# A change to a kernel

A Trainium2 kernel in raw Bass. Each change is traced through the code before it is run; then its result is given, and at the end why.

## The inputs

From the reference program:

~~~python
D_MODEL = 2048
BATCH = 1
SEQ = 256
DEPTH = 1
DEC_BATCH = 8
DEC_SEQ = 1
PAST_LEN = 2048
PAGE_SIZE = 128
POOL_WIDTH = D_MODEL // 2
POOL_WINDOWS = (2, 4, 8, 16)
N_POOL_GROUPS = len(POOL_WINDOWS)
POOL_GROUP = POOL_WIDTH // N_POOL_GROUPS
POOL_HIST = max(POOL_WINDOWS) - 1
CONV_WIDTH = D_MODEL // 2
CONV_K = 3
CONV_HIST = CONV_K - 1
D_FF = 4 * D_MODEL
IN_WIDTH = POOL_WIDTH + 3 * CONV_WIDTH + 2 * D_MODEL
N_ADA = 6
ALPHA = (2 * DEPTH) ** 0.25
BETA = (8 * DEPTH) ** -0.25
LN_EPS = 1e-5
kernel_name = "gated_pool_shortconv_deepnorm_adaln_step"
_drawn_inputs = setup_inputs
def setup_inputs(seed: int = 0) -> dict:
    key = jax.random.key(seed)
    ks = jax.random.split(key, 32)
    f32 = jnp.float32
    def nrm(k, shape, s):
        return jax.random.normal(k, shape, f32) * s
    d = {}
    d["x_prompt"] = nrm(ks[0], (BATCH, SEQ, D_MODEL), 1.0)
    d["x_sample"] = nrm(ks[1], (DEC_BATCH, DEC_SEQ, D_MODEL), 1.0)
    d["state_pool"] = nrm(ks[2], (DEPTH, DEC_BATCH, POOL_HIST, POOL_WIDTH), 1.0)
    d["state_conv"] = nrm(ks[3], (DEPTH, DEC_BATCH, CONV_HIST, CONV_WIDTH), 1.0)
    d["c_prompt"] = nrm(ks[4], (BATCH, D_MODEL), 1.0)
    d["c_sample"] = nrm(ks[5], (DEC_BATCH, D_MODEL), 1.0)
    d["w_ada"] = nrm(ks[6], (DEPTH, D_MODEL, N_ADA * D_MODEL), 0.3 * D_MODEL ** -0.5)
    d["b_ada"] = nrm(ks[7], (DEPTH, N_ADA * D_MODEL), 0.02)
    d["w_in"] = nrm(ks[8], (DEPTH, D_MODEL, IN_WIDTH), D_MODEL ** -0.5)
    d["pool_grp_w"] = nrm(ks[9], (DEPTH, N_POOL_GROUPS, POOL_GROUP, POOL_GROUP), POOL_GROUP ** -0.5)
    d["pool_scale"] = 1.0 + nrm(ks[10], (DEPTH, POOL_WIDTH), 0.1)
    d["conv_w"] = nrm(ks[11], (DEPTH, CONV_K, CONV_WIDTH), CONV_K ** -0.5)
    d["w_pool_up"] = nrm(ks[12], (DEPTH, POOL_WIDTH, D_MODEL), POOL_WIDTH ** -0.5)
    d["w_conv_up"] = nrm(ks[13], (DEPTH, CONV_WIDTH, D_MODEL), CONV_WIDTH ** -0.5)
    d["w_o"] = nrm(ks[14], (DEPTH, D_MODEL, D_MODEL), BETA * D_MODEL ** -0.5)
    d["ln1_g"] = 1.0 + nrm(ks[15], (DEPTH, D_MODEL), 0.05)
    d["ln1_b"] = nrm(ks[16], (DEPTH, D_MODEL), 0.02)
    d["w_ff1"] = nrm(ks[17], (DEPTH, D_MODEL, D_FF), D_MODEL ** -0.5)
    d["b_ff1"] = nrm(ks[18], (DEPTH, D_FF), 0.02)
    d["w_ff2"] = nrm(ks[19], (DEPTH, D_FF, D_MODEL), BETA * D_FF ** -0.5)
    d["b_ff2"] = nrm(ks[20], (DEPTH, D_MODEL), 0.02)
    d["ln2_g"] = 1.0 + nrm(ks[21], (DEPTH, D_MODEL), 0.05)
    d["ln2_b"] = nrm(ks[22], (DEPTH, D_MODEL), 0.02)
    return d
def setup_inputs(seed=0):
    import zlib
    import numpy as np
    out = dict(_drawn_inputs(seed))
    spreads = {}
    factors = {'pool_scale': 7.652, 'ln1_b': 2.88, 'b_ff1': 8.0, 'b_ff2': 8.0, 'ln2_b': 2.831}
    for name, (base, spread) in spreads.items():
        noise = np.random.default_rng([zlib.crc32(name.encode()), seed]).standard_normal(out[name].shape)
        drawn = base * np.exp(spread * noise) if base else spread * noise
        out[name] = __import__('jax').numpy.asarray(drawn.astype(out[name].dtype))
    for name, factor in factors.items():
        out[name] = (out[name] * factor).astype(out[name].dtype)
    return out
~~~

## The kernel

This version passes the check below. Parts that the changes do not touch are left out, as marked.

~~~python
from contextlib import ExitStack
import concourse.bass as bass
from concourse import mybir
F32 = mybir.dt.float32
F32R = mybir.dt.float32r
ALU = mybir.AluOpType
ACT = mybir.ActivationFunctionType
ds = bass.ds
P = 128
D = 2048
PROMPT = 256
NS = 8
TOK = PROMPT + NS
SEQS = 1 + NS
NT = D // P
PT = NT // 2
POOL_W = (2, 4, 8, 16)
HIST = max(POOL_W) - 1
CH = 2
TAPS = 3
# ... lines 21 to 23 left out
KC = 4
UC = 512
MT = UC // P
US = KC * UC
RAW = 4
HL = 2
BANKS = 4
AR = 2
ADA_UNITS = D // P // KC
# ... lines 33 to 35 left out
HW = 2 * UC
# ... lines 37 to 42 left out
T_UP = T_GRP + PT
# ... lines 44 to 50 left out
G_LAST = 7
G_UP = 9
G_MIX = 10
G_WO = 11
G_ALL = 12
V_BFF1, V_PSCALE, V_CONV, V_G1, V_B1 = 0, 64, 72, 96, 112
# ... lines 57 to 65 stand in the diff
C_AT = (GROUP - 1) * SEQS
GAP_ADA = 12
GAP_HELD = 4
GAP_FIRST, GAP_NEXT = 2, (4, 3, 3)
U2_ALL = KC + 3
LN_D = 3 + MT
C_ID, C_SEL = 0, 128
C_FIX = C_SEL + GROUP * SEQS
C_HIST = C_FIX + 64
C_ALL = C_HIST + 4 * NS
# ... lines 76 to 79 left out
def build_layer(nc, a, o):
    with ExitStack() as ctx:
        def sb(name, shape, dt=F32):
            return ctx.enter_context(nc.sbuf_tensor(name, shape, dt))
        def overlay(name, shape, dt, offset):
            return nc.alloc_sbuf_tensor_at(name, shape, dt, offset=offset)
        def here():
            return nc.sbuf_base + (-nc.sbuf_base) % 32
        def sem(name):
            return ctx.enter_context(nc.semaphore(name))
# ... lines 90 to 95 left out
        X = sb("X", [P, NT, TOK])
# ... lines 97 to 103 left out
        PB = sb("PB", [P, 2 * NT, TOK])
        H = overlay("H", [P, 2 * NT, TOK], F32R, at_p)
        at_g = here()
        G = sb("G", [P, 2 * NT, TOK])
        Gr = overlay("Gr", [P, 2 * NT, TOK], F32R, at_g)
        vec = sb("vec", [P, V_ALL])
# ... lines 110 to 112 left out
        ada_row = sb("ada_row", [P, UC])
        cst = sb("cst", [P, C_ALL])
        hist_sum = sb("hist_sum", [P, PT, NS])
        hist_conv = sb("hist_conv", [P, PT, NS * CH])
# ... lines 117 to 119 left out
        ident = cst[:, C_ID:C_ID + P]
        hist = Uf[:, 24:32, :].rearrange("p t n -> p (t n)")
        x_rows = Uf[:, 8:24, :].rearrange("p t n -> p (t n)")[:, 0:2 * D].rearrange("p (k n) -> p k n", k=2)
        x_sample = overlay("x_sample", [P, D], F32, at_w + US * 4)[0:NS, :]
# ... lines 124 to 126 left out
        first_ada = [[eight_tiles(PB, 8 * u) for u in range(ADA_UNITS)],
                     [slots[:, 0], slots[:, 1], eight_tiles(G, 16), eight_tiles(G, 24)]]
        zs = PB[:, 28:32, :].rearrange("p t n -> p (t n)")
        vs = PB[:, 4:8, :].rearrange("p t n -> p (t n)")
        ones = hist_conv[:, :, :].rearrange("p t s -> p (t s)")
        rstd, off = G[:, NT + 8, :], G[:, NT + 9, :]
        seq_tmp = G[:, 2 * NT - 1, 0:NT * SEQS].rearrange("p (t s) -> p t s", t=NT)
        res_bias = G[:, NT + 10, 0:NT * SEQS].rearrange("p (t s) -> p t s", t=NT)
        res_scale = G[:, NT + 10, NT * SEQS:NT * SEQS + NT]
        alpha_b = G[:, NT + 10, NT * (SEQS + 1):NT * (SEQS + 1) + NT]
        row_f = [ada_raw[0:3, i, :] for i in range(AR)]
        row_r = [overlay(f"row_r{i}", [P, US], F32R, at_ada + i * US * 4)[0:3, :] for i in range(AR)]
        row_hi = overlay("row_hi", [P, UC], F32R, at_row)[0:3, :]
        table_d, stat_d, stat_nd, stat_nl = (mask[0:3, i:i + 1] for i in range(4))
        off_hi, off_r, std_hi, std_r = (Gr[0:3, NT + i, 0:PROMPT] for i in (4, 6, 11, 15))
        off_t, std_t = G[0:3, NT + 5, 0:PROMPT], G[0:3, NT + 13, 0:PROMPT]
        y_rows = G[:, NT + 7, 0:NS * NT]
        std_rec = G[:, NT + 7, NS * NT:NS * NT + NS]
        pair, sum_x = Uf[:, 8:10, :], Uf[:, 10:12, :]
        early_sum, last_sum, off_sq, guess, var = (Uf[:, 16 + i, :] for i in range(5))
        banks = ctx.enter_context(nc.psum_tensor("main", [P, BANKS, 512], F32))
        bank = [banks[:, i, :] for i in range(BANKS)]
        ps_ada = ctx.enter_context(nc.psum_tensor("ps_ada", [P, 512], F32))
        ps_adat = ctx.enter_context(nc.psum_tensor("ps_adat", [P, 512], F32))
        ps_a = ctx.enter_context(nc.psum_tensor("ps_a", [P, 512], F32))
        ps_b = ctx.enter_context(nc.psum_tensor("ps_b", [P, 512], F32))
        raw_landed = [sem(f"raw_landed{i}") for i in range(RAW)]
        ada_landed = [sem(f"ada_landed{i}") for i in range(AR)]
        first_landed = [sem(f"first_landed{i}") for i in range(2 * ADA_UNITS)]
        gap_landed = [sem(f"gap_landed{i}") for i in range(GAP_ADA)]
        c_landed, x_landed, rest_landed, vec_landed, hist_landed = (
            sem("c_landed"), sem("x_landed"), sem("rest_landed"), sem("vec_landed"), sem("hist_landed"))
        hi_ready = sem("hi_ready")
        half_landed, half_hi, lo_pieces = sem("half_landed"), sem("half_hi"), sem("lo_pieces")
        u_samples, u_hi_ready = sem("u_samples"), sem("u_hi_ready")
        unit_split = sem("unit_split")
        first_rows = sem("first_rows")
        part_done = sem("part_done")
        psum_free = sem("psum_free")
        ada_used = sem("ada_used")
        row_copied = sem("row_copied")
        adat_ready = sem("adat_ready")
# ... lines 169 to 175 stand in the diff
        z_ready, proj_ready = sem("z_ready"), sem("proj_ready")
        state_psum, state_staged = sem("state_psum"), sem("state_staged")
        gates_ready, sig_ready, x_scaled = sem("gates_ready"), sem("sig_ready"), sem("x_scaled")
        pooled_ready, yp_ready, yc_ready, mixed_ready = (
            sem("pooled_ready"), sem("yp_ready"), sem("yc_ready"), sem("mixed_ready"))
        avg_ready, ln_in, ln_mean, ln_d, ln_sq, ln_sums, ln_moment, ln_var, ln_std, ln_norm = (
            sem("avg_ready"), sem("ln_in"), sem("ln_mean"), sem("ln_d"), sem("ln_sq"), sem("ln_sums"),
            sem("ln_moment"), sem("ln_var"), sem("ln_std"), sem("ln_norm"))
        u2_coef, u2_hi_ready, u2_ready, res_ready, sum_zeroed = (
            sem("u2_coef"), sem("u2_hi_ready"), sem("u2_ready"), sem("res_ready"), sem("sum_zeroed"))
        r_ready, h_hi_ready, h_ready = sem("r_ready"), sem("h_hi_ready"), sem("h_ready")
        y_tiles, y_psum, y_by_act, y_by_dve = sem("y_tiles"), sem("y_psum"), sem("y_by_act"), sem("y_by_dve")
        mask_ready, rows_landed, rows_ready = sem("mask_ready"), sem("rows_landed"), sem("rows_ready")
        off_ready, off_parts, off_rows, std_part, std_rows = (
            sem("off_ready"), sem("off_parts"), sem("off_rows"), sem("std_part"), sem("std_rows"))
# ... lines 191 to 196 stand in the diff
            rows(a[n][0]) for n in ("w_ada", "w_in", "w_pool_up", "w_conv_up", "w_o", "w_ff1", "w_ff2"))
        w_grp = a["pool_grp_w"][0].rearrange("g (c p) n -> g p c n", p=P)
        ada_u = slots
        w_half = a["w_in"][0].rearrange("(h c p) n -> h p c n", c=2, p=P)
        gap_slot = [ada_u[:, 0], ada_u[:, 1], eight_tiles(Uf, 0), eight_tiles(PB, 8),
                    eight_tiles(PB, 16), eight_tiles(PB, 24), eight_tiles(PB, 0)]
        gap_slot += [gap_slot[k] for k in (0, 1, 3, 4, 5)]
        gap_after = {7: 0, 8: 1, 9: 3, 10: 4, 11: 5}
        x_bank = [ps_a, ps_b]
        y_bank = bank + [ps_a[:, :], ps_adat[:, :], ps_b[:, :], ps_ada[:, :]]
# ... lines 207 to 223 left out
        def gap_used(k):
            return AR + (A_WO - 2) * ADA_UNITS + k + 1
# ... lines 226 to 229 left out
        def half_cols(n):
            return slice(n % HU * HW, n % HU * HW + HW)
# ... lines 232 to 235 left out
        def _(sp):
            def load_main(s, n, src, size=US):
                sp.wait_ge(unit_split, slot_free(n))
                chunks = size // src.shape[-1]
                dst = raw[:, s, 0:size].rearrange("p (c n) -> p c n", c=chunks)
                sp.dma_start(dst, src).then_inc(raw_landed[s], 16)
            def load_ada(b, u, col):
                s = u % AR
                sp.wait_ge(ada_used, slot_free(ADA_UNITS * (b - 2) + u))
                sp.dma_start(ada_u[:, s], w_ada[u][:, :, ds(col, UC)]).then_inc(ada_landed[s], 16)
# ... lines 246 to 248 left out
            def load_first(b, u):
                for h, tile in enumerate((SH1, SC1)):
                    col = (tile + 2 * b) * P
                    sp.dma_start(first_ada[b][u][:, :, h * 2 * P:(h + 1) * 2 * P],
                                 w_ada[u][:, :, col:col + 2 * P]).then_inc(first_landed[ADA_UNITS * b + u], 16)
            def load_in(n):
                if n < 2 * HU:
                    load_main(n % RAW, n, w_half[n // HU][:, :, half_cols(n)])
                else:
# ... lines 258 to 272 stand in the diff
            sp.wait_ge(c_t_psum, 1)
            for u in range(ADA_UNITS - 1):
                load_first(1, u)
                load_in(3 + u)
            load_first(1, ADA_UNITS - 1)
# ... lines 278 to 280 left out
            for t in range(2):
                sp.dma_start(x_rows[:, t, UC:D], xp[t][:, UC:D]).then_inc(rest_landed, 16)
# ... lines 283 to 293 left out
            with sp.Fori(1, 3) as q:
                with sp.Fori(0, 4) as i:
                    n0 = sp.snap(q * 16 + i * 4)
                    for j in range(4):
                        load_main(j, n0 + j, w_in[ds(q, 1)][0][:, :, ds((i * 4 + j) * UC, UC)])
                        if j % AR:
                            load_pair(q * 4 + i, j, (i * 16 + q * 4 + 4) * P)
            for i, tile in enumerate(LATE_TILES):
                for j in range(4):
                    load_main(j, i * 4 + 48 + j, w_in[3][:, :, (i * 4 + j) * UC:(i * 4 + j + 1) * UC])
# ... lines 304 to 307 left out
            def load_up(n, with_ada):
                for j in range(4):
                    load_main(j, n * 4 + U_UP + j, (w_pu if j < 2 else w_cu)[j % 2][:, :, ds(n * UC, UC)])
                    if with_ada and j % AR:
                        load_pair(n + A_UP, j, (n * NT + GA1) * P)
            def load_wo(n):
                for j in range(4):
                    load_main(j, n * 4 + U_WO + j, w_o[j][:, :, ds(n * UC, UC)])
                    if n < len(MIX_TILES) and j % AR:
                        load_pair(n + A_MIX, j, MIX_TILES[n] * P)
            def load_gap(k):
                if k in gap_after:
                    sp.wait_ge(ada_used, gap_used(gap_after[k]))
                elif k < 2:
                    sp.wait_ge(ada_used, gap_used(-1))
                elif k < GAP_HELD:
                    sp.wait_ge(part_done, done(U_WO - 1))
                else:
                    sp.wait_ge(part_done, done(U_FF - 1))
                col = (GA2 + 4 + k // ADA_UNITS * 4) * P
                sp.dma_start(gap_slot[k], w_ada[k % ADA_UNITS][:, :, col:col + UC]).then_inc(gap_landed[k], 16)
            def load_ff1(q, i, j):
                load_main(j, q * 32 + i * 4 + U_FF + j, w_ff1[j][:, :, ds((q * 4 + i) * UC, UC)])
            def load_ff2(q):
                with sp.Fori(0, 4) as i:
                    for j in range(4):
                        load_main(j, q * 32 + i * 4 + U_FF + 16 + j,
                                  w_ff2[ds(q * 4 + j, 1)][0][:, :, ds(i * UC, UC)])
            with sp.Fori(0, 3) as n:
# ... lines 337 to 355 left out
            sp.wait_ge(ada_used, gap_used(GAP_ADA - 1))
            for i, name in enumerate(("ln2_g", "ln2_b")):
                for r in range(3):
                    sp.dma_start(ada_raw[r:r + 1, i, :], a[name]).then_inc(rows_landed, 16)
            with sp.Fori(2, 4) as i:
# ... lines 361 to 363 left out
            with sp.Fori(1, 4) as q:
                with sp.Fori(0, 4) as i:
# ... lines 366 to 369 left out
            for k, (t, c) in enumerate(y_part):
                cols = slice(c * UC, (c + 1) * UC)
                wait_y_copied(sp, k)
                sp.dma_start(yp[t][:, cols], raw[:, t, cols]).then_inc(y_out, 16)
                if k == 5:
                    sp.wait_ge(ys_copied, 1)
                    sp.dma_start(o["y_sample"].rearrange("s o (t f) -> (s o t) f", f=P),
                                 raw[:, 2, 0:P]).then_inc(y_out, 16)
            sp.wait_ge(y_out, 9 * 16)
# ... lines 379 to 384 stand in the diff
                           a["state_conv"][0].rearrange("s h n -> (s h) n")).then_inc(hist_landed, 16)
# ... lines 386 to 392 stand in the diff
                     src[:, first:PT, 0:PROMPT - step], ALU.add)
                g_cp(dst[:, first:PT, 0:step], src[:, first:PT, 0:step])
                pool.drain()
            window(A8, z8, 0, 1)
            window(B8, A8, 2, 2)
# ... lines 398 to 400 left out
            for g, s in enumerate(sums):
                two = slice(2 * g, 2 * g + 2)
                fix = cst[:, C_FIX + 16 * g:C_FIX + 16 * g + 16].unsqueeze(1).to_broadcast([P, 2, 16])
                g_tt(s[:, :, 0:16], s[:, :, 0:16], fix, ALU.mult)
                g_tt(s[:, :, PROMPT:TOK], PB[:, two, PROMPT:TOK], hist_sum[:, two, :], ALU.add)
            pool.drain()
            for g, s in enumerate(sums):
                g_ts(A8[:, 2 * g:2 * g + 2, :], s, 1.0 / POOL_W[g], None, ALU.mult)
            pool.drain()
            g_tt(A8, A8, z8, ALU.subtract)
            pool.drain()
            g_cp(U[:, POOL_HI:POOL_HI + PT, :], A8)
            pool.drain()
            g_tt(U[:, POOL_LO:POOL_LO + PT, :], A8, U[:, POOL_HI:POOL_HI + PT, :].bitcast(F32),
# ... lines 415 to 417 left out
            pool.dma_start(o["new_conv_sample"][0][:, 0:CH - 1, :],
                           a["state_conv"][0][:, 1:CH, :]).then_inc(state_out, 16)
            pool.wait_ge(state_staged, 4)
            for dst, src in ((o["new_pool_prompt"][0][0], zs[0:HIST]),
                             (o["new_pool_sample"][0][:, HIST - 1, :], zs[HIST:HIST + NS]),
                             (o["new_conv_prompt"][0][0], vs[V_AT:V_AT + CH]),
                             (o["new_conv_sample"][0][:, CH - 1, :], vs[V_AT + CH:V_AT + CH + NS])):
                pool.dma_start(dst, src[:, 0:PT * P]).then_inc(stage_out, 16)
# ... lines 426 to 429 left out
            def per_seq(col):
                return vec[:, col:col + NT].unsqueeze(2).to_broadcast([P, NT, SEQS])
# ... lines 432 to 434 left out
            g_tt(seq_tmp, sc2, per_seq(V_B1), ALU.mult)
# ... lines 436 to 442 left out
            g_tt(res_bias, ga2, per_seq(V_BFF2), ALU.mult)
            pool.drain()
            g_tt(res_bias, res_bias, alpha_b.unsqueeze(2).to_broadcast([P, NT, SEQS]), ALU.add)
            pool.drain()
            for t in range(NT):
                g_ts(X[:, t, 0:PROMPT], G[:, t, 0:PROMPT], res_scale[:, t:t + 1], res_bias[:, t, 0:1],
                     ALU.mult, ALU.add)
            xs = X[:, :, PROMPT:TOK]
            g_tt(xs, G[:, 0:NT, PROMPT:TOK], res_scale.unsqueeze(2).to_broadcast([P, NT, NS]), ALU.mult)
            pool.drain()
            g_tt(xs, xs, res_bias[:, :, 1:SEQS], ALU.add)
# ... lines 454 to 460 left out
            for i in range(AR):
                for c in range(4):
                    cols = slice(c * UC, (c + 1) * UC)
                    g_cp(row_hi, row_f[i][:, cols])
                    g_ts(row_f[i][:, cols], row_f[i][:, cols], cst[0:3, C_ID + 1:C_ID + 2], None, ALU.mult)
                    pool.drain()
                    g_ts(row_hi, row_hi.bitcast(F32), table_d, None, ALU.mult)
                    pool.drain()
                    r = g_tt(row_r[i][:, cols], row_f[i][:, cols], row_hi.bitcast(F32), ALU.add)
                    pool.drain()
            r.then_inc(rows_ready, 1)
            g_s = G[:, 0:NT, PROMPT:TOK]
            pool.wait_ge(off_ready, 1)
            g_tt(g_s, g_s, off[:, PROMPT:TOK].unsqueeze(1).to_broadcast([P, NT, NS]), ALU.subtract)
            pool.drain()
            g_tt(g_s, g_s, vec[:, V_G2:V_G2 + NT].unsqueeze(2).to_broadcast([P, NT, NS]), ALU.mult)
            pool.wait_ge(std_inv, 1)
            pool.drain()
            g_tt(g_s, g_s, std_rec.unsqueeze(1).to_broadcast([P, NT, NS]), ALU.mult)
            pool.drain()
            g_tt(y_rows.rearrange("p (s t) -> p t s", t=NT), g_s,
                 vec[:, V_B2:V_B2 + NT].unsqueeze(2).to_broadcast([P, NT, NS]), ALU.add).then_inc(ys_ready, 1)
        @block.scalar
        def _(act):
            def hi_part(s, nth, n, size=US):
# ... lines 486 to 499 stand in the diff
                else:
                    act.wait_ge(ada_used, (b - 1) * ADA_UNITS + AR)
                if isinstance(b, int) and b == 0:
                    act.wait_ge(vec_psum, 1)
# ... lines 504 to 517 stand in the diff
                for t in (2 * h, 2 * h + 1):
                    nc.scalar.activation(Uf[:, KC + t, 0:PROMPT], X[:, t, 0:PROMPT], ACT.Identity,
                                         bias=ada[:, SH1 + t, 0:1], scale=ada[:, SC1 + t, 0:1])
                act.drain()
                act.wait_ge(u_samples, h + 1)
# ... lines 523 to 529 stand in the diff
            nc.scalar.activation(half_of(w_hi, 0), half_of(raw, 0), ACT.Copy).then_inc(half_hi, 1)
            half_u(0)
            act.wait_ge(raw_landed[0], landed(0))
# ... lines 533 to 538 stand in the diff
                    half_u(1)
                if 8 <= n < 14:
                    copy_x((2 * n - 12, 2 * n - 11))
                if n == 12:
                    copy_row(2, 3)
            with act.Fori(1, 3) as q:
# ... lines 545 to 553 left out
            nc.scalar.mul(X[:, :, :], X[:, :, :], ALPHA).then_inc(x_scaled, 1)
# ... lines 555 to 559 left out
            def sigmoid(t, n, count):
                act.wait_ge(gates_ready, count)
                return nc.scalar.activation(G[:, t:t + n, :], G[:, t:t + n, :], ACT.Sigmoid)
# ... lines 563 to 572 left out
            for rows_, stage in ((slice(0, HIST + NS), zs), (slice(V_AT, V_AT + CH + NS), vs)):
                nc.scalar.copy(stage[rows_, 0:512], ps_a[rows_, :]).then_inc(state_staged, 1)
                nc.scalar.copy(stage[rows_, 512:1024], ps_b[rows_, :]).then_inc(state_staged, 1)
# ... lines 576 to 596 left out
            def last_squares(l):
                act.wait_ge(u2_coef, 1)
                nc.scalar.activation(hist_sum[:, 0, 0:1], ones[:, 0:1], ACT.Sqrt)
                for t in range(NT - MT, NT):
                    act.wait_ge(ln_d, LN_D * l + 3 + t - (NT - MT) + 1)
                    nc.scalar.activation(G[:, NT + t, :], G[:, t, :], ACT.Square).then_inc(ln_sq, 1)
                    if l:
                        scale_y(t)
            def scale_y(t):
                nc.scalar.activation(X[:, t, 0:PROMPT], G[:, t, 0:PROMPT], ACT.Identity,
                                     scale=vec[:, V_G2 + t:V_G2 + t + 1]).then_inc(y_tiles, 1)
# ... lines 608 to 631 left out
            for t in range(KC):
# ... lines 633 to 635 left out
                nc.scalar.copy(U[:, t, :], Uf[:, KC + t, :]).then_inc(u2_hi_ready, 1)
            for c in range(1, 4):
# ... lines 638 to 643 left out
                nc.scalar.copy(U[:, 8 * c:8 * c + 4, :], Uf[:, 8 * c + 4:8 * c + 8, :]).then_inc(u2_hi_ready, 1)
            def square(b, i):
# ... lines 646 to 649 left out
                nc.scalar.copy(H[:, 4 * i:4 * i + 4, :], r).then_inc(h_hi_ready, 1)
# ... lines 651 to 677 left out
            nc.scalar.activation(std_t, rstd[0:3, 0:PROMPT], ACT.Identity,
                                 scale=cst[0:3, C_ID + 2:C_ID + 3]).then_inc(std_part, 1)
            act.wait_ge(col_ready, 1)
            for k in by_act:
# ... lines 682 to 685 left out
                if k == 4:
                    act.wait_ge(ys_psum, 1)
                    nc.scalar.copy(raw[:, 2, 0:P], bank[0][:, 0:P]).then_inc(ys_copied, 1)
        @block.vector
        def _(dve):
            tt, ts, stt, cp = (nc.vector.tensor_tensor, nc.vector.tensor_scalar,
# ... lines 692 to 696 left out
            def take_ada(g, *tiles):
                dve.wait_ge(adat_ready, g + 1)
                w = len(tiles) * SEQS
                src = ps_adat[:, 0:MT * w].rearrange("p (t s) -> p t s", t=MT)
                for k, tile in enumerate(tiles):
                    at = w - SEQS * (k + 1)
                    bias = vec[:, ds(tile + V_BADA, MT)].unsqueeze(2).to_broadcast([P, MT, SEQS])
                    r = tt(ada[:, ds(tile, MT), :], src[:, :, at:at + SEQS], bias, ALU.add)
                r.then_inc(ada_ready, 1)
            def split(hi, lo, value):
                dve.drain()
                cp(hi, value)
                dve.drain()
                return tt(lo, value, hi.bitcast(F32), ALU.subtract)
            def make_u(q):
                dve.drain()
                for k in range(KC):
                    t = q * KC + k
                    ts(Uf[:, ds(q * 8 + KC + k, 1), 0:PROMPT], X[:, ds(t, 1), 0:PROMPT],
                       ada[:, ds(t + SC1, 1), 0:1].rearrange("p a b -> p (a b)"),
                       ada[:, ds(t + SH1, 1), 0:1].rearrange("p a b -> p (a b)"), ALU.mult, ALU.add)
# ... lines 718 to 720 left out
                tt(s, X[:, ds(t, KC), PROMPT:TOK], ada[:, ds(t + SC1, KC), 1:SEQS], ALU.mult)
                dve.drain()
                tt(s, s, ada[:, ds(t + SH1, KC), 1:SEQS], ALU.add)
# ... lines 724 to 730 left out
            cp(c_t[:, :, C_AT:C_AT + SEQS], ps_adat[:, 0:NT * SEQS].rearrange("p (t s) -> p t s", t=NT)).then_inc(c_t_ready, 1)
            unit_row = [cst[:, C_ID + i:C_ID + i + 1] for i in range(3)]
            tt(mask[:, 0:1], unit_row[0], unit_row[2], ALU.add)
            tt(mask[:, 1:2], unit_row[0], unit_row[1], ALU.add)
            dve.drain()
            tt(mask[:, 0:1], mask[:, 0:1], unit_row[1], ALU.subtract)
            tt(mask[:, 1:2], mask[:, 1:2], unit_row[2], ALU.subtract)
            ts(mask[:, 3:4], unit_row[2], -1.0, None, ALU.mult)
# ... lines 739 to 759 stand in the diff
                else:
                    dve.wait_ge(hi_ready, n + 1)
                if n < 2 * HU:
                    cols = slice(p * 2 * P, (p + 1) * 2 * P)
                    lo, r, hi = (w.rearrange("p (c n) -> p c n", c=2)[:, :, cols]
                                 for w in (w_lo[:, n % HL, :], raw[:, n % RAW, :], w_hi[:, n % HL, :]))
                else:
                    cols = slice(p * P, (p + 1) * P)
# ... lines 768 to 772 left out
            def take_half(h):
                dve.wait_ge(adat_ready, h + 1)
                src = ps_adat[:, 0:MT * SEQS].rearrange("p (t s) -> p t s", t=MT)
                for k, tile in enumerate((SH1 + 2 * h, SC1 + 2 * h)):
                    bias = vec[:, V_BADA + tile:V_BADA + tile + 2].unsqueeze(2).to_broadcast([P, 2, SEQS])
# ... lines 778 to 783 stand in the diff
                dve.drain()
                tt(s2, s2, ada[:, SH1 + 2 * h:SH1 + 2 * h + 2, 1:SEQS], ALU.add).then_inc(u_samples, 1)
            def lo_half_u(h):
# ... lines 787 to 793 stand in the diff
            lo_half_u(0)
            lo_piece(0, 2)
            def half_block(n):
                if n == HU - 1:
                    take_half(1)
                for p in range(PAIRS):
                    t = n % HU * 8 + 2 * p
                    dst = PB[:, t:t + 2, :] if t < 32 else G[:, t - 32:t - 30, :]
                    src = banks[:, p % 2 * 2:p % 2 * 2 + 2, 0:TOK]
                    dve.wait_ge(part_done, done(n, p))
                    if n < HU:
                        cp(dst, src).then_inc(psum_free, 1)
                    else:
                        tt(dst, src, dst, ALU.add).then_inc(psum_free, 1)
                    if p == 0:
                        lo_piece(n, PAIRS - 1)
                    else:
                        lo_piece(n + 1, p - 1)
                    if n == HU - 1 and p == 1:
                        lo_half_u(1)
# ... lines 814 to 819 stand in the diff
                    tt(v, v, y, ALU.mult)
                    dve.drain()
                if at == 9:
                    for t in range(PT):
                        w = V_CONV + 2 * PT + t
                        ts(y[:, t, :], v[:, t, :], vec[:, w:w + 1], None, ALU.mult)
                    dve.drain()
                if at in (10, 11):
                    k = 11 - at
                    back = TAPS - 1 - k
                    for t in range(PT):
                        w = V_CONV + PT * k + t
                        stt(y[:, t, back:PROMPT], v[:, t, 0:PROMPT - back], vec[:, w:w + 1],
# ... lines 833 to 839 stand in the diff
                    dve.drain().then_inc(proj_ready, 1)
                    dve.wait_ge(pooled_ready, 1)
                    cp(U[:, CONV_HI:CONV_HI + PT, :], y)
                if at == 14:
                    dve.drain()
                    tt(H[:, XC:XC + PT, :], y, U[:, CONV_HI:CONV_HI + PT, :].bitcast(F32),
                       ALU.subtract).then_inc(yc_ready, 1)
            def in_block(q, i, steady=True):
                for j in range(4):
                    last = not steady and i == 3 and j == 3
                    lo_part((j + 1) % RAW, q * 16 + 4 * i + j + 1, GW if last else US)
                    for m in range(MT):
                        t = 16 * i + 4 * j + m
                        dst = PB[:, t, :] if t < 32 else G[:, t - 32, :]
                        dve.wait_ge(part_done, done(q * 16 + 4 * i + j, m))
                        tt(dst, bank[m][:, 0:TOK], dst, ALU.add).then_inc(psum_free, 1)
# ... lines 856 to 867 left out
            dve.wait_ge(x_ready, NT)
            def first_tiles(n, tiles):
                for m in tiles:
                    dve.wait_ge(part_done, done(n, m))
                    cp(G[:, 4 * n + m - 32, :], bank[m][:, 0:TOK]).then_inc(psum_free, 1)
# ... lines 873 to 890 left out
            for g in range(4):
                dve.wait_ge(part_done, done(U_GRP + g))
                for m in range(2):
                    t = 2 * g + m
                    ts(Uf[:, POOL_LO + t, :], bank[t % BANKS][:, 0:TOK], vec[:, V_PSCALE + t:V_PSCALE + t + 1],
                       None, ALU.mult).then_inc(psum_free, 1)
# ... lines 897 to 904 left out
            def up_block(n):
                for j in range(4):
# ... lines 907 to 909 left out
                    for m in range(MT):
                        dve.wait_ge(part_done, done(n * 4 + U_UP + j, m))
                        g = G[:, ds(n * 4 + NT * (j // 2) + m, 1), :].rearrange("p a n -> p (a n)")
                        tt(g, bank[m][:, 0:TOK], g, ALU.mult).then_inc(psum_free, 1)
# ... lines 914 to 922 left out
            def add_gated(n, x0, gate):
                dve.drain()
                for m in range(MT):
# ... lines 926 to 929 left out
                    tt(small[:, m, :], bank[m][:, PROMPT:TOK], gt[:, 1:SEQS], ALU.mult).then_inc(psum_free, 1)
# ... lines 931 to 942 left out
            def early_total():
                dve.drain()
                tt(early_sum, sum_x[:, 0, :], sum_x[:, 1, :], ALU.add).then_inc(ln_in, 1)
# ... lines 946 to 948 left out
            def early_norm(l, j):
# ... lines 950 to 960 left out
                if j == 2:
# ... lines 962 to 967 left out
                    tt(G[:, NT, :], G[:, NT, :], G[:, NT + 1, :], ALU.add).then_inc(ln_sums, 1)
            def last_gated(n, gate):
                dve.drain()
                for m in range(MT):
# ... lines 972 to 975 left out
                    stt(G[:, t, 0:PROMPT], bank[m][:, 0:PROMPT], gt[:, 0:1], G[:, t, 0:PROMPT],
                        ALU.mult, ALU.add).then_inc(psum_free, 1)
                    dve.drain()
                    tt(G[:, t, PROMPT:TOK], G[:, t, PROMPT:TOK], small[:, m, :], ALU.add).then_inc(ln_d, 1)
# ... lines 980 to 983 left out
            def norm(l):
                sq = G[:, 2 * NT - MT:2 * NT, :]
                for k in (0, 2):
                    dve.wait_ge(ln_sq, LN_D * l + 3 + k + 2)
                    tt(sq[:, k, :], sq[:, k, :], sq[:, k + 1, :], ALU.add).then_inc(ln_sums, 1)
# ... lines 989 to 996 left out
                stt(var, ps_b[:, 0:TOK], EPS, off_sq, ALU.add, ALU.subtract).then_inc(ln_var, 1)
# ... lines 998 to 1106 left out
            stt(off_r, off_hi.bitcast(F32), stat_nd, off_t, ALU.mult, ALU.add).then_inc(off_rows, 1)
# ... lines 1108 to 1112 left out
            stt(std_r, std_hi.bitcast(F32), stat_d, std_t, ALU.mult, ALU.add).then_inc(std_rows, 1)
# ... lines 1114 to 1116 left out
            for k in by_dve:
                t, c = y_part[k]
                dve.wait_ge(y_psum, k + 1)
                ts(raw[:, t, c * UC:(c + 1) * UC], y_bank[k], rcol[:, t:t + 1], None, ALU.mult).then_inc(y_by_dve, 1)
        @block.tensor
        def _(pe):
# ... lines 1123 to 1149 left out
            def hist_sums():
                pe.wait_ge(hist_landed, 2 * 16)
                for t in range(PT):
                    g = C_HIST + NS * (t // 2)
                    mm(ps_b[:, NS * t:NS * (t + 1)], hist[0:NS * HIST, t * P:(t + 1) * P],
                       cst[0:NS * HIST, g:g + NS], start=True, stop=True)
            def hist_turn():
                for t in range(PT):
                    c0 = PT * NS + NS * CH * t
                    r = nc.tensor.transpose(ps_b[:, c0:c0 + NS * CH], hist[0:NS * CH, (PT + t) * P:(PT + t + 1) * P],
                                            ident[0:NS * CH, 0:NS * CH])
                r.then_inc(hist_psum, 1)
            def first_unit(b, u):
                if b and u == 0:
                    pe.wait_ge(row_copied, b)
                pe.wait_ge(first_landed[ADA_UNITS * b + u], 2 * 16)
                r = four_chunks(u, first_ada[b][u])
                if u == ADA_UNITS - 1:
# ... lines 1168 to 1170 left out
            def half_unit(n):
                h = n // HU
                pe.wait_ge(u_ready, h + 1)
                for p in range(PAIRS):
# ... lines 1175 to 1177 left out
                    for e in range(2):
                        for c in range(2):
                            r = three(bank[p % 2 * 2 + e][:, 0:TOK], w_of(n % HL, c, 2 * p + e, HW), U[:, 2 * h + c, :],
                                      U[:, KC + 2 * h + c, :], c == 0, c == 1)
                    r.then_inc(part_done, 1)
            def ada_unit(b, u, g, at, first, last):
# ... lines 1184 to 1186 left out
                four_chunks(u, ada_u[:, u % AR], at, first, last).then_inc(ada_used, 1)
            def ada_pair(b, j, g, at, first, last):
                if j % AR == 0:
                    for u in range(j, j + AR):
                        ada_unit(b, u, g, at, first, last)
            def ada_turn(g, blocks=1):
# ... lines 1193 to 1196 left out
                for m in range(MT):
                    r = mm(ps_adat[:, w * m:w * (m + 1)], ada_row[:, m * P:(m + 1) * P],
                           cst[:, C_SEL:C_SEL + w], start=True, stop=True)
                r.then_inc(adat_ready, 1)
            pe.sem_inc(part_done, HL * MT)
            pe.wait_ge(c_landed, 3 * 16)
            for t in range(NT):
                r = nc.tensor.transpose(ps_adat[:, SEQS * t:SEQS * (t + 1)], raw[0:SEQS, 3, t * P:(t + 1) * P],
# ... lines 1205 to 1245 stand in the diff
                    first_unit(1, 2)
                    first_unit(1, 3)
                if n == HU - 1:
                    ada_turn(1)
                if n >= HU - 1 and n % 2 == 0:
                    b, j = divmod(n - HU + 1, 4)
                    ada_pair(b + 2, j, 2, SEQS * (b + 1), b == 0, b == 1)
                if n == 2 * HU - 1:
                    ada_turn(2, 2)
# ... lines 1255 to 1262 stand in the diff
            for m in range(MT):
                pe.wait_ge(lo_pieces, PAIRS * n + m + 1)
                if m % 2 == 0:
                    pe.wait_ge(psum_free, pair_free(PAIRS * n + m // 2))
                for c in range(KC):
                    r = three(bank[m][:, 0:TOK], w_of(n % HL, c, m), U[:, c, :], U[:, KC + c, :], c == 0, c == KC - 1)
# ... lines 1269 to 1288 left out
            for g in range(4):
                pe.wait_ge(unit_split, split_done(U_GRP + g))
                for m in range(2):
                    t = 2 * g + m
                    pe.wait_ge(psum_free, bank_free(T_GRP + t))
                    for c in range(2):
                        k = 2 * g + c
                        r = three(bank[t % BANKS][:, 0:TOK], w_of(g % HL, c, m, 2 * P), U[:, POOL_HI + k, :],
# ... lines 1297 to 1299 left out
            for t in range(PT):
                b, cols = (ps_a, ps_b)[t // 4], slice(t % 4 * P, t % 4 * P + P)
                nc.tensor.transpose(b[0:HIST + NS, cols], PB[:, Z + t, PROMPT - HIST:TOK], ident)
                r = mm(b[V_AT:V_AT + CH + NS, cols], PB[:, CC + t, PROMPT - CH:TOK], ident, start=True, stop=True)
# ... lines 1304 to 1319 left out
            def pe_early_mean(l):
                pe.wait_ge(ln_in, 2 * l + 1)
                mm(ps_a[:, 0:TOK], ones, early_sum, start=True, stop=True).then_inc(ln_mean, 1)
# ... lines 1323 to 1341 left out
            def full_mean(l):
                pe.wait_ge(ln_d, LN_D * (l + 1))
                mm(ps_adat[:, 0:TOK], ones, G[:, NT - 1, :], start=False, stop=True).then_inc(ln_mean, 1)
# ... lines 1345 to 1362 left out
            at = gap_ada(0, GAP_FIRST)
# ... lines 1364 to 1386 left out
            at = gap_ada(at, GAP_NEXT[0])
# ... lines 1388 to 1448 left out
            nc.tensor.transpose(bank[0][:, 0:P], y_rows, ident).then_inc(ys_psum, 1)
# ... lines 1450 to 1479 left out
~~~

## The check

Each version is built for the chip and then run in the instruction-level simulator with its race detector on. The run must end, and the outputs must be finite and agree with the reference within bounds. A version can fail by a data race, a semaphore race, a deadlock, NaN or inf, wrong values, a read of memory that it has not written, or a refusal by the build. The simulator fills memory that was never written with NaN and refuses most reads of bytes that still belong to an earlier tile.

## Change 1, to the kernel above

~~~diff
--- before.py
+++ after.py
@@ -57,9 +57,11 @@
 V_BADA, V_BFF2, V_G2 = 128, 224, 240
 V_B2 = 256
 V_ALL = 272
-VECTORS = ((V_BFF1, 4 * NT, "b_ff1"), (V_PSCALE, PT, "pool_scale"), (V_CONV, TAPS * PT, "conv_w"),
-           (V_G1, NT, "ln1_g"), (V_B1, NT, "ln1_b"), (V_BADA, 6 * NT, "b_ada"),
-           (V_BFF2, NT, "b_ff2"), (V_G2, NT, "ln2_g"), (V_B2, NT, "ln2_b"))
+VECTORS = ((V_BADA, 6 * NT, "b_ada"), (V_BFF2, NT, "b_ff2"), (V_G2, NT, "ln2_g"))
+MORE_VECTORS = ((V_BFF1, 4 * NT, "b_ff1"), (V_PSCALE, PT, "pool_scale"), (V_CONV, TAPS * PT, "conv_w"),
+                (V_G1, NT, "ln1_g"), (V_B1, NT, "ln1_b"), (V_B2, NT, "ln2_b"))
+X_FIRST = 2
+V_PS, S_PS = 192, 336
 SH1, SC1, GA1, SH2, SC2, GA2 = (NT * i for i in range(6))
 LATE_TILES = (GA1 + 4, SC2 + 4, SC2 + 8, GA2)
 MIX_TILES = (SH2 + 4, SC2 + 12)
@@ -169,7 +171,8 @@
         ada_ready = sem("ada_ready")
         c_t_psum, c_t_ready = sem("c_t_psum"), sem("c_t_ready")
         vec_psum, vec_ready = sem("vec_psum"), sem("vec_ready")
-        hist_psum, hist_ready = sem("hist_psum"), sem("hist_ready")
+        hist_psum, hist_copied, hist_ready = sem("hist_psum"), sem("hist_copied"), sem("hist_ready")
+        more_vec_landed, more_x_landed = sem("more_vec_landed"), sem("more_x_landed")
         x_psum, x_ready = sem("x_psum"), sem("x_ready")
         zeroed = sem("zeroed")
         u_ready = sem("u_ready")
@@ -191,6 +194,11 @@
         col_psum, col_ready, std_inv = sem("col_psum"), sem("col_ready"), sem("std_inv")
         ys_ready, ys_psum, ys_copied = sem("ys_ready"), sem("ys_psum"), sem("ys_copied")
         state_out, stage_out, y_out = sem("state_out"), sem("stage_out"), sem("y_out")
+        more_vec = G[:, 0:2, :]
+        def vector_rows(name):
+            src = a[name][0]
+            return (src.rearrange("k (r n) -> (k r) n", n=P) if len(src.shape) == 2
+                    else src.rearrange("(r n) -> r n", n=P))
         def rows(w):
             return w.rearrange("(u c p) n -> u p c n", c=KC, p=P)
         w_ada, w_in, w_pu, w_cu, w_o, w_ff1, w_ff2 = (
@@ -258,15 +266,13 @@
                     load_main(n % RAW, n, w_in[0][:, :, n * UC:(n + 1) * UC])
             sp.dma_start(raw[0:SEQS - NS, 3, :], a["c_prompt"]).then_inc(c_landed, 16)
             sp.dma_start(raw[SEQS - NS:SEQS, 3, :], a["c_sample"]).then_inc(c_landed, 16)
-            sp.dma_start(cst[:, :], a["cst"]).then_inc(c_landed, 16)
             xp = a["x_prompt"][0].rearrange("(t p) n -> t p n", p=P)
-            sp.dma_start(x_sample, a["x_sample"][:, 0, :]).then_inc(x_landed, 16)
-            for t in range(2):
-                sp.dma_start(x_rows[:, t, 0:UC], xp[t][:, 0:UC]).then_inc(x_landed, 16)
             first = raw[:, 0, :].rearrange("p (c n) -> p c n", c=2)
             for u in range(ADA_UNITS):
                 load_first(0, u)
             sp.dma_start(first[:, :, 0:UC], w_half[0][:, :, 0:UC]).then_inc(half_landed, 16)
+            for t in range(2):
+                sp.dma_start(x_rows[:, t, X_FIRST * P:UC], xp[t][:, X_FIRST * P:UC]).then_inc(more_x_landed, 16)
             sp.dma_start(first[:, :, UC:HW], w_half[0][:, :, UC:HW]).then_inc(raw_landed[0], 16)
             load_in(1)
             load_in(2)
@@ -379,6 +385,10 @@
         @block.gpsimd
         def _(pool):
             nc.gpsimd.memset(c_t[:, :, :], 0.0).then_inc(zeroed, 1)
+            pool.wait_ge(first_landed[ADA_UNITS - 1], 2 * 16)
+            for at, n, name in MORE_VECTORS:
+                pool.dma_start(more_vec[at % (2 * P) % P:at % (2 * P) % P + n, at // (2 * P), 0:P],
+                               vector_rows(name)).then_inc(more_vec_landed, 16)
             pool.dma_start(hist[0:NS * HIST, 0:PT * P],
                            a["state_pool"][0].rearrange("s h n -> (s h) n")).then_inc(hist_landed, 16)
             pool.dma_start(hist[0:NS * CH, PT * P:2 * PT * P],
@@ -386,7 +396,13 @@
             g_tt, g_ts, g_cp = nc.gpsimd.tensor_tensor, nc.gpsimd.tensor_scalar, nc.gpsimd.tensor_copy
             z8 = PB[:, Z:Z + PT, :]
             A8, B8 = Uf[:, POOL_LO:POOL_LO + PT, :], Uf[:, WIN:WIN + PT, :]
-            pool.wait_ge(hist_ready, 1)
+            pool.wait_ge(hist_copied, 1)
+            hd = hist_conv[:, :, :].rearrange("p t (k s) -> p t k s", k=CH)
+            for k in range(CH):
+                w = vec[:, V_CONV + PT * k:V_CONV + PT * (k + 1)].unsqueeze(2).to_broadcast([P, PT, NS])
+                g_tt(hd[:, :, k], hd[:, :, k], w, ALU.mult)
+            pool.drain()
+            g_tt(hd[:, :, 0], hd[:, :, 0], hd[:, :, 1], ALU.add).then_inc(hist_ready, 1)
             pool.wait_ge(z_ready, 1)
             def window(dst, src, first, step):
                 g_tt(dst[:, first:PT, step:PROMPT], src[:, first:PT, step:PROMPT],
@@ -486,14 +502,13 @@
                 act.wait_ge(raw_landed[s], landed(nth))
                 act.wait_ge(part_done, split_slot_free(n))
                 nc.scalar.activation(w_hi[:, s % HL, 0:size], raw[:, s, 0:size], ACT.Copy).then_inc(hi_ready, 1)
-            def load_rows(at, rows_, name):
-                c, r = divmod(at, P)
-                src = a[name][0]
-                src = (src.rearrange("k (r n) -> (k r) n", n=P) if len(src.shape) == 2
-                       else src.rearrange("(r n) -> r n", n=P))
-                act.dma_start(ada_row[r:r + rows_, c * P:(c + 1) * P], src).then_inc(vec_landed, 16)
+            act.dma_start(cst[:, :], a["cst"]).then_inc(c_landed, 16)
+            act.dma_start(x_sample, a["x_sample"][:, 0, :]).then_inc(x_landed, 16)
+            xp = a["x_prompt"][0].rearrange("(t p) n -> t p n", p=P)
+            for t in range(2):
+                act.dma_start(x_rows[:, t, 0:X_FIRST * P], xp[t][:, 0:X_FIRST * P]).then_inc(x_landed, 16)
             for at, n, name in VECTORS:
-                load_rows(at, n, name)
+                act.dma_start(ada_row[at % P:at % P + n, 0:P], vector_rows(name)).then_inc(vec_landed, 16)
             def copy_row(g, b):
                 if isinstance(b, int) and b < 2:
                     act.wait_ge(first_rows, b + 1)
@@ -504,14 +519,19 @@
                 else:
                     act.wait_ge(adat_ready, g)
                 nc.scalar.copy(ada_row[:, :], ps_ada[:, :]).then_inc(row_copied, 1)
+            def copy_samples(tiles, src):
+                return nc.scalar.copy(X[:, tiles, PROMPT:TOK], src.rearrange("p (t s) -> p t s", s=NS))
             def copy_x(tiles):
                 for t in tiles:
                     act.wait_ge(x_psum, t + 1)
-                    src = bank[t] if t < KC else x_bank[t % 2]
-                    r = nc.scalar.copy(X[:, t, 0:PROMPT], src[:, 0:PROMPT])
+                    src = bank[t][:, 0:PROMPT] if t < X_FIRST else x_bank[t % 2][:, 0:PROMPT]
+                    if t in (X_FIRST, X_FIRST + 1):
+                        src = ps_a[:, (t - X_FIRST) * PROMPT:(t - X_FIRST + 1) * PROMPT]
+                    r = nc.scalar.copy(X[:, t, 0:PROMPT], src)
                     if t == 0:
-                        r = nc.scalar.copy(X[:, :, PROMPT:TOK],
-                                           src[:, PROMPT:PROMPT + NT * NS].rearrange("p (t s) -> p t s", t=NT))
+                        r = copy_samples(slice(0, X_FIRST), bank[0][:, PROMPT:PROMPT + X_FIRST * NS])
+                    if t == X_FIRST:
+                        r = copy_samples(slice(X_FIRST, NT), ps_b[:, S_PS:S_PS + (NT - X_FIRST) * NS])
                     r.then_inc(x_ready, 1)
             def half_u(h):
                 act.wait_ge(ada_ready, h + 1)
@@ -523,7 +543,7 @@
                 nc.scalar.copy(U[:, 2 * h:2 * h + 2, :], Uf[:, KC + 2 * h:KC + 2 * h + 2, :]).then_inc(u_hi_ready, 1)
             def half_of(w, h):
                 return w[:, 0, :].rearrange("p (c n) -> p c n", c=2)[:, :, h * UC:(h + 1) * UC]
-            copy_x(range(KC))
+            copy_x(range(X_FIRST))
             copy_row(0, 0)
             act.wait_ge(half_landed, 16)
             act.wait_ge(part_done, split_slot_free(0))
@@ -533,6 +553,16 @@
             nc.scalar.activation(half_of(w_hi, 1), half_of(raw, 1), ACT.Copy).then_inc(hi_ready, 1)
             for n in range(N_IN):
                 hi_part((n + 1) % RAW, (n + 1) // RAW, n + 1)
+                if n == 1:
+                    copy_x(range(X_FIRST, KC))
+                if n == 3:
+                    act.wait_ge(hist_psum, 1)
+                    nc.scalar.copy(vec[:, 0:P], ps_b[:, V_PS:V_PS + P])
+                    nc.scalar.copy(vec[:, V_B2:V_ALL], ps_b[:, V_PS + P:V_PS + P + NT])
+                    nc.scalar.copy(hist_sum[:, :, :], ps_b[:, 0:PT * NS].rearrange("p (t s) -> p t s", t=PT))
+                    nc.scalar.copy(hist_conv[:, :, :].rearrange("p t (k s) -> p t k s", k=CH),
+                                   ps_b[:, PT * NS:PT * NS * 3].rearrange("p (t s k) -> p t k s", t=PT, k=CH)
+                                   ).then_inc(hist_copied, 1)
                 if n == 5:
                     copy_row(1, 1)
                 if n == 6:
@@ -739,21 +769,12 @@
             dve.drain()
             ts(mask[:, 2:3], mask[:, 1:2], -1.0, None, ALU.mult).then_inc(mask_ready, 1)
             dve.wait_ge(vec_psum, 1)
-            cp(vec[:, :], ps_a[:, 0:V_ALL]).then_inc(vec_ready, 1)
+            cp(vec[:, P:2 * P], ps_a[:, 0:P]).then_inc(vec_ready, 1)
             dve.drain()
             for t in (SC1, SC2):
                 v = vec[:, V_BADA + t:V_BADA + t + NT]
                 ts(v, v, 1.0, None, ALU.add)
             dve.drain()
-            dve.wait_ge(hist_psum, 1)
-            cp(hist_sum[:, :, :], ps_b[:, 0:PT * NS].rearrange("p (t s) -> p t s", t=PT))
-            hc = ps_b[:, PT * NS:PT * NS * 3].rearrange("p (t s k) -> p t s k", t=PT, k=CH)
-            hd = hist_conv[:, :, :].rearrange("p t (k s) -> p t k s", k=CH)
-            for k in range(CH):
-                w = vec[:, V_CONV + PT * k:V_CONV + PT * (k + 1)].unsqueeze(2).to_broadcast([P, PT, NS])
-                tt(hd[:, :, k], hc[:, :, :, k], w, ALU.mult)
-            dve.drain()
-            tt(hd[:, :, 0], hd[:, :, 0], hd[:, :, 1], ALU.add).then_inc(hist_ready, 1)
             def lo_piece(n, p):
                 if n == 0 and p < 2:
                     dve.wait_ge(half_hi, 1)
@@ -778,6 +799,7 @@
                     r = tt(ada[:, tile:tile + 2, :], src[:, 2 * k:2 * k + 2, :], bias, ALU.add)
                 r.then_inc(ada_ready, 1)
                 dve.drain()
+                dve.wait_ge(x_ready, X_FIRST * (h + 1))
                 x2 = slice(2 * h, 2 * h + 2)
                 s2 = Uf[:, KC + 2 * h:KC + 2 * h + 2, PROMPT:TOK]
                 tt(s2, X[:, x2, PROMPT:TOK], ada[:, SC1 + 2 * h:SC1 + 2 * h + 2, 1:SEQS], ALU.mult)
@@ -787,7 +809,7 @@
                 dve.wait_ge(u_hi_ready, h + 1)
                 lo = slice(KC + 2 * h, KC + 2 * h + 2)
                 tt(U[:, lo, :], Uf[:, lo, :], U[:, 2 * h:2 * h + 2, :].bitcast(F32), ALU.subtract).then_inc(u_ready, 1)
-            dve.wait_ge(x_ready, KC)
+            dve.wait_ge(x_ready, X_FIRST)
             lo_piece(0, 0)
             lo_piece(0, 1)
             take_half(0)
@@ -814,6 +836,7 @@
             def conv_step(at):
                 v, y = PB[:, CC:CC + PT, :], PB[:, XC:XC + PT, :]
                 if at == 3:
+                    dve.wait_ge(hist_ready, 1)
                     dve.drain().then_inc(z_ready, 1)
                 if at == 8:
                     dve.drain()
@@ -833,7 +856,7 @@
                             y[:, t, back:PROMPT], ALU.mult, ALU.add)
                     dve.drain()
                 if at == 12:
-                    tt(y[:, :, PROMPT:TOK], y[:, :, PROMPT:TOK], hd[:, :, 0], ALU.add)
+                    tt(y[:, :, PROMPT:TOK], y[:, :, PROMPT:TOK], hist_conv[:, :, 0:NS], ALU.add)
                     dve.drain()
                     tt(y, y, PB[:, BC:BC + PT, :], ALU.mult)
                 if at == 13:
@@ -1205,41 +1228,49 @@
                                         ident[0:SEQS, 0:SEQS])
             r.then_inc(c_t_psum, 1)
             pe.wait_ge(c_t_ready, 1)
-            pe.wait_ge(x_landed, 3 * 16)
-            for t in range(NT):
-                c0 = PROMPT + NS * t
-                nc.tensor.transpose(bank[0][:, c0:c0 + NS], x_sample[:, t * P:(t + 1) * P], ident[0:NS, 0:NS])
             def turn_x(tiles):
                 for t in tiles:
                     if t >= KC + 2:
                         pe.wait_ge(x_ready, t - 1)
-                    b = bank[t] if t < KC else x_bank[t % 2]
+                    b = bank[t] if t < X_FIRST else x_bank[t % 2]
+                    if t in (X_FIRST, X_FIRST + 1):
+                        b = ps_a[:, (t - X_FIRST) * PROMPT:(t - X_FIRST + 1) * PROMPT]
                     for k in range(2):
                         r = nc.tensor.transpose(b[:, k * P:(k + 1) * P], x_rows[:, k, t * P:(t + 1) * P], ident)
                     r.then_inc(x_psum, 1)
             def warm(count):
                 for k in range(count):
                     nc.tensor.transpose(bank[3][:, 0:P], ident, ident)
-            turn_x(range(KC))
+            def turn_samples(tiles, dst):
+                for t in tiles:
+                    c0 = NS * (t - tiles[0])
+                    nc.tensor.transpose(dst[:, c0:c0 + NS], x_sample[:, t * P:(t + 1) * P], ident[0:NS, 0:NS])
             first_unit(0, 0)
+            pe.wait_ge(x_landed, 3 * 16)
+            turn_samples(range(X_FIRST), bank[0][:, PROMPT:TOK + NS])
+            turn_x(range(X_FIRST))
             pe.wait_ge(vec_landed, len(VECTORS) * 16)
-            nc.tensor.transpose(ps_a[:, 0:P], ada_row[:, 0:P], ident)
-            nc.tensor.transpose(ps_a[:, P:2 * P], ada_row[:, P:2 * P], ident)
-            nc.tensor.transpose(ps_a[:, 2 * P:V_ALL], ada_row[0:V_ALL - 2 * P, 2 * P:3 * P],
-                                ident[0:NT, 0:NT]).then_inc(vec_psum, 1)
+            nc.tensor.transpose(ps_a[:, 0:P], ada_row[:, 0:P], ident).then_inc(vec_psum, 1)
             first_unit(0, 1)
-            hist_sums()
-            hist_turn()
-            pe.wait_ge(x_ready, KC)
-            warm(4)
+            warm(6)
             first_unit(0, 2)
-            warm(5)
+            warm(6)
             first_unit(0, 3)
             warm(5)
             ada_turn(0)
-            warm(24)
+            pe.wait_ge(more_x_landed, 2 * 16)
+            pe.wait_ge(vec_ready, 1)
+            turn_samples(range(X_FIRST, NT), ps_b[:, S_PS:512])
+            turn_x(range(X_FIRST, KC))
+            warm(12)
             for n in range(2 * HU):
                 if n == 3:
+                    pe.wait_ge(x_ready, KC)
+                    pe.wait_ge(more_vec_landed, len(MORE_VECTORS) * 16)
+                    nc.tensor.transpose(ps_b[:, V_PS:V_PS + P], more_vec[:, 0, 0:P], ident)
+                    nc.tensor.transpose(ps_b[:, V_PS + P:V_PS + P + NT], more_vec[0:NT, 1, 0:P], ident[0:NT, 0:NT])
+                    hist_sums()
+                    hist_turn()
                     first_unit(1, 0)
                     first_unit(1, 1)
                 if n == 5:
@@ -1255,8 +1286,8 @@
                 half_unit(n)
                 if n == HU:
                     pe.wait_ge(rest_landed, 2 * 16)
-                    pe.wait_ge(vec_ready, 1)
-                    pe.wait_ge(hist_ready, 1)
+                    pe.wait_ge(x_ready, KC)
+                    pe.wait_ge(hist_copied, 1)
                 if HU <= n < HU + 6:
                     turn_x((2 * n - 10, 2 * n - 9))
             n = 2 * HU
~~~

### Trace

1. The hunks in order.
 - Constants: `VECTORS` shrinks to three names, `MORE_VECTORS` holds six; `X_FIRST = 2`, `V_PS = 192`, `S_PS = 336`.
 - Semaphores `hist_copied`, `more_vec_landed`, `more_x_landed`; the view `more_vec = G[:, 0:2, :]`.
 - SP: drops the `cst`, `x_sample` and first x loads; adds `x_rows` columns 256:512 after `load_first(0, u)`.
 - Pool: loads `more_vec` and scales the conv history.
 - ACT: loads `cst`, `x_sample`, `x_rows` columns 0:256 and the vectors; copies x as tiles 0-1, then 2-3 at n == 1; copies vectors and history at n == 3.
 - DVE: copies only `vec[:, P:2 * P]`, loses the history work, waits on `x_ready` per half and on `hist_ready` at step 3.
 - PE: splits the sample transposes into 2 tiles early and 14 after `ada_turn(0)`; vectors and history move to n == 3.

2. Vector rows. `b_ada` goes to rows 0:96, `b_ff2` to 96:112, `ln2_g` to 112:128, so all 128 rows of `ada_row[:, 0:P]` are written, and the transpose gives vec 128:256. In `MORE_VECTORS`, rows 0:64, 64:72, 72:96, 96:112 and 112:128 fill tile 0; `V_B2 = 256` gives 256 % 256 % 128 = 0 and tile 1, rows 0:16. The second transpose reads exactly `more_vec[0:NT, 1, 0:P]`. Every byte read is written.

3. Does anything overwrite `G[:, 0:2]` first? 8192 input columns over HW = 1024 give HU = 8. `half_block(n)` writes tile t = 8n + 2p, so G tile 0 is first written at n = 4, after `part_done` of unit 4. PE reads `more_vec` before `half_unit(3)`. Closed.

4. Layout of ps_b. History sums 0:64, conv history 64:192, vectors 192:320 and 320:336, samples 336:448. No overlap. The samples must be copied before PE writes the bank at n == 3: `pe.wait_ge(x_ready, KC)` stands there, and the increment for tile 2 hangs on the sample copy. Before tile 5 reuses ps_b at n == HU, PE waits for `hist_copied`.

5. Bank ps_a now holds both tiles 2 and 3. Can ACT read tile 2 while PE writes tile 3? The Trainium skill's page "PSUM — Partial Sum Buffer" says that two engines on one bank and quadrant collide even at disjoint columns. `copy_x(range(X_FIRST, KC))` follows `hi_part` of unit 2, which reuses slot 0 of `w_hi`; `pe.sem_inc(part_done, HL * MT)` credits two free slots, so unit 2 needs unit 0 finished. `half_unit(0)` comes after `turn_x(range(X_FIRST, KC))` in PE order. The earlier DVE read of ps_a is closed by `pe.wait_ge(vec_ready, 1)`.

6. X reads. For h = 0, DVE waits `x_ready` 2 before `take_half(0)`, whose `ada_ready` gates `half_u(0)`. For h = 1, DVE waits 4. ACT's own reads of tiles 2-3 at n == 6 follow waits on unit 3 and later, which PE starts only after `x_ready` 4. Sample tiles 0:2 come from bank 0 columns 256:272, width 16, and are copied before the `x_ready` increment.

7. History. ACT fills vec 0:128, vec 256:272, `hist_sum` and `hist_conv`, then increments `hist_copied`. The source order (t s k) is turned into (t k s). Pool multiplies both taps in SBUF, drains, adds and signals `hist_ready`; DVE waits for it at step 3 and reads `hist_conv[:, :, 0:NS]`, which is tap slot 0. Pool touches no PSUM. No cycle appears: Pool waits for ACT, ACT for PE, and PE for Pool's DMAs, which are issued before Pool's wait.

8. Next, `x_sample`. It is `overlay("x_sample", [P, D], F32, at_w + US * 4)`: offset 8192 bytes, length 2048 * 4 = 8192 bytes. A split slot is US * 4 = 8192 bytes and HL = 2, so it covers slot 1 of the first split tensor at `at_w`. The allocation lines are left out, but the order in which the pair is used, hi then lo, points to `w_hi[:, 1, :]`. Who writes that slot first, and is it after the last read of `x_sample`?

9. The writer is ACT: at loop n = 0, `hi_part(1, 0, 1)` writes `w_hi[:, 1, 0:2048]`. It waits for `raw_landed[1]` and for `part_done` of a free slot, already credited by the initial increment of 8. Before it ACT has passed: `x_psum` 2, `first_rows`, `vec_psum`, `half_landed`, `ada_ready` 1, `u_samples` 1 and `raw_landed[0]`.

10. The readers on PE are `turn_samples(range(X_FIRST, NT), ps_b[:, S_PS:512])`, 14 transposes of `x_sample[:, t * P:(t + 1) * P]`. They stand after `ada_turn(0)`, behind `more_x_landed` and `vec_ready`. The latest PE event that ACT has seen is `adat_ready` 1, through DVE's `take_half(0)` and `ada_ready`. That increment is on `ada_turn(0)` itself, before the 14 transposes. Nothing reports their end to ACT until `x_psum` 3, first waited for at n == 1, one `hi_part` too late.

11. Does another path close it? `u_samples` and `u_hi_ready` are raised by DVE and ACT and carry PE only up to `adat_ready` 1. `raw_landed[0]` and `raw_landed[1]` come from SP, whose queue waits on none of these transposes; the order in which its DMAs are issued is not completion order, as "DMA: Bandwidth & Descriptors" in the Trainium skill states. Before the change, `copy_x(range(KC))` waited for `x_psum` 1 to 4 first, and all sixteen sample transposes preceded `x_psum` 1. That cover now reaches only tiles 0 and 1.

12. The alternative: if the lower tensor were `w_lo`, slot 1 would first be written by `lo_piece(1, 0)` after `part_done` of unit 0, and the reads would be ordered. The printed lines do not show the base, so this remains a real doubt.

13. Weighing: vectors, PSUM columns, history and semaphore counts close. The one opening is the late read of `x_sample` against ACT's early write of split slot 1. The two can overlap on some schedules even if the usual timing gives correct values, which a race detector would report. The forecast is a data race in SBUF, with the unseen base of `at_w` as the main reason for doubt.

Verdict before the run: it fails with a data race (chance of passing: 38 in 100).

### Result

The version passed the check. It also gave the right result on a Trainium2 chip.

## Why change 1 passed

A near version failed with a data race:

~~~text
PsumBankConflict: PSUM bank conflict (core 0): PE WRITE(ps_b) and the earlier Activation READ(ps_b) both use PSUM bank 7, partitions 0-31, and nothing orders them: the earlier instruction is Activation instruction #20 and engine PE is only synchronized with Activation instructions through #18.
Prior Instruction I-915 : ACT TensorCopy out=[dt.float32@X_set+784:[[4224, 128], [264, 14], [1, 8]]] in=[dt.float32@ps_b_set+336:[[512, 128], [1, 112]]]  update:S[x_ready]++1
[cut]
~~~

From that version to this one:

~~~diff
--- before.py
+++ after.py
@@ -1266,4 +1266,5 @@
             for n in range(2 * HU):
                 if n == 3:
+                    pe.wait_ge(x_ready, KC)
                     pe.wait_ge(more_vec_landed, len(MORE_VECTORS) * 16)
                     nc.tensor.transpose(ps_b[:, V_PS:V_PS + P], more_vec[:, 0, 0:P], ident)
~~~

The riskiest place is bank `ps_b`. ACT reads 112 sample columns from it (14 tiles of 8, from `S_PS` = 336) in the `copy_x(range(X_FIRST, KC))` of trip `n == 1`. At `n == 3` PE writes columns 192 to 336 and the history columns of the same bank. The columns are disjoint, but the PSUM page guards by bank and quadrant, as does the message.

The line that closes it is `pe.wait_ge(x_ready, KC)`. The increment for tile 2 is attached to the sample copy and tile 3 follows, so a count of 4 covers both.

The near version lacks exactly that wait. Its message names the PE write of `ps_b` and the ACT copy into X of `[264, 14], [1, 8]`, read from `ps_b` at +336, with PE synchronized only through #18 of #20. Likely #18 is the `hi_part` of unit 2, which PE follows through DVE's pieces before `half_unit(2)`. The tile 2 copy and the sample copy come after it.

Banks `ps_a` and `ps_b` are filled before `half_unit(0)`, while `copy_x` for tiles 2 and 3 stands after the `hi_part` that needs unit 0 finished. The reuse of `ps_b` for x tiles is held by the wait on `hist_copied`.

The trace in hindsight. Step 8 went wrong: "points to `w_hi[:, 1, :]`". Only `at_w + US * 4` is printed, and the order in which hi and lo are used says nothing about addresses. Steps 9 to 11 and the forecast rest on that guess. Step 12 named the alternative, in which `lo_piece(1, 0)` follows `part_done` of unit 0, and step 13 still ranked the guess first. The clean race-detector run speaks against the `w_hi` placement.

Step 3 has HU = 8, which is false. ACT copies tiles `2 * n - 12` from n = 8, and PE turns tiles `2 * n - 10` from n = HU; both must begin at tile 4, so HU is 7. The first write of G at n = 4 still holds.

Step 4 found the deciding wait. Step 6 holds for ACT's reads at n == 6; a second chain is PE's `x_ready` wait at n == 3, then `ada_turn(1)`, then `ada_ready` 2. Step 10 is wrong that nothing reports the end of the 14 transposes to ACT until `x_psum` 3: the `hi_part` of unit 2 already waits for unit 0, as step 5 says. That is still after the write of slot 1 that step 9 names.

To carry over. When new columns are packed into a PSUM bank that another engine still reads, check that the writer waits for a count reached only after the last read of that bank, even at disjoint columns. An overlap of SBUF overlays needs a printed base before it can carry a forecast.
